# A change to a kernel

A Trainium2 kernel in raw Bass. Each change is traced through the code before it is run; then its result is given, and at the end why.

## The inputs

From the reference program:

~~~python
D_MODEL = 2048
BATCH = 1
SEQ = 256
DEPTH = 1
D_MIX = D_MODEL
D_ATTN = D_MIX // 2
D_SSM = D_MIX - D_ATTN
HEAD_DIM = 64
N_Q_HEADS = D_ATTN // HEAD_DIM
N_KV_HEADS = 2
Q_PER_KV = N_Q_HEADS // N_KV_HEADS
D_KV = N_KV_HEADS * HEAD_DIM
WINDOW = 128
BLOCK = 128
NUM_BUCKETS = 32
MAX_DISTANCE = 128
SSM_GROUP = 16
N_SSM_GROUPS = D_SSM // SSM_GROUP
SSM_STATE = 64
DT_MIN = 0.001
DT_MAX = 0.1
N_EXPERT_GROUPS = 4
EXPERTS_PER_GROUP = 8
TOP_K = 2
D_FF_EXPERT = 512
D_IN_PROJ = D_ATTN + 2 * D_KV + D_SSM
EPS = 1e-6
NEG_INF = -1e30
kernel_name = "hymba_swa_s5_hiermoe_block"
_drawn_inputs = setup_inputs
def setup_inputs(seed: int = 0) -> dict:
    key = jax.random.key(seed)
    ks = jax.random.split(key, 32)
    f32 = jnp.float32
    nrm = lambda k, shape, scale: jax.random.normal(k, shape, f32) * scale
    L = DEPTH
    G, P, HG = N_SSM_GROUPS, SSM_STATE, SSM_GROUP
    NG, E, F = N_EXPERT_GROUPS, EXPERTS_PER_GROUP, D_FF_EXPERT
    lam_im = (jnp.pi * jnp.arange(P, dtype=f32))[None, None, :] + nrm(ks[6], (L, G, P), 0.01)
    log_dt = jax.random.uniform(ks[7], (L, G), f32, math.log(DT_MIN), math.log(DT_MAX))
    return {
        "x": nrm(ks[0], (BATCH, SEQ, D_MODEL), 1.0),
        "rel_bias_table": nrm(ks[1], (NUM_BUCKETS, N_Q_HEADS), 0.5),
        "g_norm_mix": 1.0 + nrm(ks[2], (L, D_MODEL), 0.02),
        "w_in": nrm(ks[3], (L, D_MODEL, D_IN_PROJ), D_MODEL ** -0.5),
        "attn_sinks": nrm(ks[4], (L, N_Q_HEADS), 0.5),
        "lam_re": -0.5 + nrm(ks[5], (L, G, P), 0.01),
        "lam_im": lam_im,
        "log_dt": log_dt,
        "ssm_b_re": nrm(ks[8], (L, G, P, HG), (2.0 * HG) ** -0.5),
        "ssm_b_im": nrm(ks[9], (L, G, P, HG), (2.0 * HG) ** -0.5),
        "ssm_c_re": nrm(ks[10], (L, G, HG, P), (2.0 * P) ** -0.5),
        "ssm_c_im": nrm(ks[11], (L, G, HG, P), (2.0 * P) ** -0.5),
        "ssm_d": nrm(ks[12], (L, G, HG), 1.0),
        "w_glu": nrm(ks[13], (L, D_SSM, D_SSM), D_SSM ** -0.5),
        "b_glu": nrm(ks[14], (L, D_SSM), 0.02),
        "g_attn_out": 1.0 + nrm(ks[15], (L, D_ATTN), 0.02),
        "g_ssm_out": 1.0 + nrm(ks[16], (L, D_SSM), 0.02),
        "w_out": nrm(ks[17], (L, D_MIX, D_MODEL), D_MIX ** -0.5),
        "g_norm_ffn": 1.0 + nrm(ks[18], (L, D_MODEL), 0.02),
        "w_router_group": nrm(ks[19], (L, D_MODEL, NG), D_MODEL ** -0.5),
        "b_router_group": nrm(ks[20], (L, NG), 0.01),
        "w_router_expert": nrm(ks[21], (L, NG, D_MODEL, E), D_MODEL ** -0.5),
        "b_router_expert": nrm(ks[22], (L, NG, E), 0.01),
        "w_gate": nrm(ks[23], (L, NG, E, D_MODEL, F), D_MODEL ** -0.5),
        "w_up": nrm(ks[24], (L, NG, E, D_MODEL, F), D_MODEL ** -0.5),
        "w_down": nrm(ks[25], (L, NG, E, F, D_MODEL), F ** -0.5),
        "g_final": 1.0 + nrm(ks[26], (D_MODEL,), 0.02),
    }
def setup_inputs(seed=0):
    import zlib
    import numpy as np
    out = dict(_drawn_inputs(seed))
    spreads = {}
    factors = {'attn_sinks': 3.529,
     'lam_re': 8.0,
     'b_glu': 6.556,
     'g_attn_out': 4.316,
     'g_ssm_out': 4.005,
     'g_norm_ffn': 3.786,
     'b_router_group': 4.876,
     'b_router_expert': 7.642,
     'g_final': 2.902}
    for name, (base, spread) in spreads.items():
        noise = np.random.default_rng([zlib.crc32(name.encode()), seed]).standard_normal(out[name].shape)
        drawn = base * np.exp(spread * noise) if base else spread * noise
        out[name] = __import__('jax').numpy.asarray(drawn.astype(out[name].dtype))
    for name, factor in factors.items():
        out[name] = (out[name] * factor).astype(out[name].dtype)
    return out
~~~

## The kernel

This version passes the check below. Parts that the changes do not touch are left out, as marked.

~~~python
from contextlib import ExitStack
import concourse.bass as bass
from concourse import mybir
F32 = mybir.dt.float32
F32R = mybir.dt.float32r
I32 = mybir.dt.int32
ALU = mybir.AluOpType
ACT = mybir.ActivationFunctionType
AX = mybir.AxisListType.X
P = 128
D, T, TB = 2048, 256, 2
DC = D // P
NH, HD = 16, 64
W = 128
G, SC, NS = 64, 16, 64
NPAIR = G // 2
Q = 4
NCH = T // Q
HP = NPAIR // 2
NE, NG, EG, FF = 32, 4, 8, 512
SLOTS = 2 * T
CAP = 64
XMAX = SLOTS // CAP
PADDED = SLOTS + CAP
RING, SLOT = 6, 4096
PRE = 2
N_WIN, N_GLU, N_OUT = 9, 2, 8
NPRE = N_WIN + N_GLU + N_OUT
EPS = 1e-6
NEG = -1e30
PI = 3.14159265358979
MAGIC = 12582912.0
TWO_PI_HI = 6.28125
TWO_PI_LO = 2 * PI - TWO_PI_HI
def bcast(ap, axis, n):
    v = ap.unsqueeze(axis)
    shape = list(v.shape)
    shape[axis] = n
    return v.broadcast_to(shape)
class Count:
    def __init__(self, sem):
        self.sem, self.n = sem, 0
    def inc(self, ins, by=1):
        self.n += by
        ins.then_inc(self.sem, by)
        return self.n
def hymba_block(nc, a, out):
    with ExitStack() as ctx:
        def sem(name):
            return ctx.enter_context(nc.semaphore(name))
        with nc.sbuf_tensor("ring_mem", [P, RING * SLOT], F32) as ring_mem, \
                nc.sbuf_tensor("arena", [P, 2 * 9216 + 2 * 4096], F32) as arena:
            pass
        def over(name, floats, dt=F32):
            return ctx.enter_context(nc.sbuf_tensor(name, [P, floats], dt))
# ... lines 56 to 62 left out
        psum = ctx.enter_context(nc.psum_tensor("psum", [P, 8, 512], F32))
        skew = nc.dram_tensor("bias_skew", [NH, P, 384], F32, kind="Internal")
# ... lines 65 to 74 left out
        def small(name, shape, dt=F32):
            return ctx.enter_context(nc.sbuf_tensor(name, [P] + shape, dt))
        ssm_params = ctx.enter_context(nc.sbuf_tensor("ssm_params", [P, 42 * NPAIR], F32))
        at = [0]
        def param(*shape):
            n = 1
            for k in shape:
                n *= k
            v = ssm_params[:, at[0]:at[0] + n]
            at[0] += n
            return v.rearrange("p (k j) -> p k j", k=shape[0]) if len(shape) > 1 else v
# ... lines 86 to 108 left out
        BP = (M0 + 2048, BP1)
# ... lines 110 to 139 left out
        x1_squares = view(M0 + 2048, [TB, D])
        sel = view(R2, [TB, SLOTS])
        sel_r = sel_part[:, :].rearrange("p (b n) -> p b n", b=TB)
        selw = view(R2 + 1024, [TB, SLOTS])
        wrow = view(R2 + 3072, [PADDED])
        keep = R2 + 3072 + PADDED
        hs = view(rt, [DC, CAP])
        gated_h = view(R2 + 1024, [FF])
        hid = view(R2 + 1536, [4, CAP])
        wmask = view(R2 + 1792, [CAP])
        g_fin = view(M0 + 9216, [D])
        result = view(M0 + 9216 + 2048, [TB, D])
        slot_row = view(R2 + 2560, [2, T])
        place = view(M0 + 9216 + 6144, [T])
        sgate = view(M0 + 4096, [8, T])
        ysq = view(M0 + 6144, [8, T])
        attn_sq = view(M0 + 8192, [8, T])
        ssm = view(R2 + 2048, [8, T])
        ssm_rs = view(M0 + 1024, [T])
        y_first = view(M0 + 7168, [4, T])
        ident, ones = small("ident", [P]), small("ones", [P])
        g_mix, g_ffn = small("g_mix", [DC]), small("g_ffn", [DC])
        g_attn, g_ssm = small("g_attn", [8]), small("g_ssm", [8])
        d_skip, b_glu = small("d_skip", [8]), small("b_glu", [8])
        sinks, b_rt = small("sinks", [NH]), small("b_rt", [NG + NE])
        lam_r, lam_i, dt = param(NPAIR), param(NPAIR), param(NPAIR)
        pw_r, pw_i = param(Q + 1, NPAIR), param(Q + 1, NPAIR)
        rev_r, rev_i = param(Q, NPAIR), param(Q, NPAIR)
        e_r, e_i = param(6, NPAIR), param(6, NPAIR)
        mag, ang, rot, sn, cs, c1, c2, c3, c4 = (param(NPAIR) for _ in range(9))
        y_rows = ssm_params[:, 0:2 * 512].rearrange("p (b n) -> p b n", b=2)
        slot_diag = ssm_params[:, 0:512].rearrange("p (k b n) -> p k b n", k=2, b=TB)
        stat = small("stat", [32])
        mxs, sums, recs, esink = ([small(f"{n}{k}", [2, 2]) for k in range(2)] for n in ("mxs", "sums", "recs", "esink"))
        tok_sq = small("tok_sq", [TB, N_OUT])
        landed = [sem(f"ring{k}_landed") for k in range(RING)]
        consumed = sem("ring_consumed")
        x_in, x_again = [sem("x_in0"), sem("x_in1")], sem("x_again")
        small_in, ssm_in, t5_in = sem("small_in"), sem("ssm_in"), sem("t5_in")
        router_in, gfin_in = sem("router_in"), sem("gfin_in")
        const_ready = sem("const_ready")
        pool_self = sem("pool_self")
        dve, act = sem("dve_self"), sem("act_self")
        x_sq = sem("x_sq")
        h_ready = sem("h_ready")
        xT_t, xT_out, rstd_mm, hT_ready = sem("xT_t"), sem("xT_out"), sem("rstd_mm"), sem("hT_ready")
        proj_out = sem("proj_out")
        table_ready, row_done, row_out, row_dma = sem("table_ready"), sem("row_done"), sem("row_out"), sem("row_dma")
        bias_in = sem("bias_in")
        ssm_mag, ssm_sin = sem("ssm_mag"), sem("ssm_sin")
        dt_ready, ang_ready = sem("dt_ready"), sem("ang_ready")
        u4_ready, u4_act = sem("u4_ready"), sem("u4_act")
        bp_ready, cp_ready = sem("bp_ready"), sem("cp_ready")
        bt_t, bt_out = sem("bt_t"), sem("bt_out")
        toep_zero, toep_mm, toep_out = sem("toep_zero"), sem("toep_mm"), sem("toep_out")
        v_mm, v_read = sem("v_mm"), sem("v_read")
        w_ready, y_mm, y_out = sem("w_ready"), sem("y_mm"), sem("y_out")
        sc_mm, sc_read, sc_ready = sem("sc_mm"), sem("sc_read"), sem("sc_ready")
        probs = sem("probs")
        normed, pt_t, pt_out, pv_mm, pv_out = (sem(n) for n in ("normed", "pt_t", "pt_out", "pv_mm", "pv_out"))
        asq_ready, asq_mm, asq_rt, attn_out = (sem(n) for n in ("asq_ready", "asq_mm", "asq_rt", "attn_out"))
        gelu_in, gelu_out = sem("gelu_in"), sem("gelu_out")
        glu_mm, glu_sig, ssq_ready, ssq_mm, ssq_rt, ssm_out = (sem(n) for n in (
            "glu_mm", "glu_sig", "ssq_ready", "ssq_mm", "ssq_rt", "ssm_out"))
        mix_hi_ready, mix_lo_ready, w_hi_ready, w_lo_ready = (sem(n) for n in (
            "mix_hi_ready", "mix_lo_ready", "w_hi_ready", "w_lo_ready"))
        x1_out, x1_sq, x1_rt, h2_ready = (sem(n) for n in (
            "x1_out", "x1_sq", "x1_rt", "h2_ready"))
        x1_t, x1T_out, router_mm = sem("x1_t"), sem("x1T_out"), sem("router_mm")
        logit, gexp, eexp = sem("logit"), sem("gexp"), sem("eexp")
# ... lines 210 to 224 left out
        itab = ctx.enter_context(nc.sbuf_tensor("itab", [P, 80], I32))
        base_i, xexp_i, xbase_i, nx_i = itab[:, 0:32], itab[:, 32:40], itab[:, 40:48], itab[:, 48:49]
        rs = lambda o, shape: view(rt + o, shape)
        lg = rs(0, [TB, NG + NE])
        iota_s = view(R2 + 2048, [SLOTS])
        rev_iota = small("rev_iota", [NE])
        iota_e = small("iota_e", [NE])
# ... lines 232 to 249 left out
        rowf = view(keep + 296, [3, XMAX])
        y_tmp = view(R2 + 3072, [SLOTS])
        iota_e2 = view(keep + 264, [NE])
        tri = view(keep + 136, [P])
# ... lines 254 to 256 left out
        def glu_rows(k):
            return a["w_glu"].rearrange("(c p) n -> p c n", p=P)[:, :, 512 * k:512 * (k + 1)]
        proj_bank = lambda n: n % 2 if n < 6 else 0
        GLU_BANKS = (0, 1, 4, 5)
        GATHER_BANKS = (4, 5, 6, 7, 0, 1)
        W_IN_COLS = [1280 + 256 * k for k in range(4)] + [1024] + [256 * k for k in range(4)]
        def slot3(k, chunks):
            return ring[k].rearrange("p (c n) -> p c n", c=chunks)
        GATE_A, UP_A, GATE_B, UP_B, DOWN_A, DOWN_B = range(6)
        ring_of = lambda k: (PRE + k) % RING
        def expert_source(k, e):
            e1 = bass.ds(e, 1)
            if k in (GATE_A, GATE_B):
                return a["w_gate"].rearrange("e (p c) f -> e p c f", p=P)[e1, :, 8 * (k == GATE_B):8 * (k == GATE_B) + 8, :]
            if k in (UP_A, UP_B):
                return a["w_up"].rearrange("e (p c) f -> e p c f", p=P)[e1, :, 8 * (k == UP_B):8 * (k == UP_B) + 8, :]
            return a["w_down"].rearrange("e (p c) d -> e p c d", p=P)[e1, :, 2 * (k == DOWN_B):2 * (k == DOWN_B) + 2, :]
        @block.sync
        def _(sp):
            for b in range(TB):
                sp.dma_start(x1[:, b, :], a["x"][P * b:P * (b + 1), :]).then_inc(x_in[b], 16)
            def room(n):
                if n - PRE >= N_WIN + N_GLU:
                    sp.wait_ge(w_lo_ready, 2 * (n - PRE - N_WIN - N_GLU) + 2)
                elif n >= PRE:
                    sp.wait_ge(consumed, n - PRE + 1)
# ... lines 283 to 292 left out
            for k in range(N_OUT):
# ... lines 294 to 297 left out
                if k == 0:
                    sp.wait_ge(gelu_in, 2)
                    sp.wait_ge(sc_mm, 8)
                    for b in range(TB):
                        sp.dma_start(x1[:, b, :], a["x"][P * b:P * (b + 1), :]).then_inc(x_again, 16)
            def fetch(e, block_no, first=False):
                for k in range(RING):
                    if first:
                        if k == 0:
                            sp.wait_ge(consumed, NPRE)
                    else:
                        sp.wait_ge(consumed, NPRE + RING * (block_no - 1) + k + 1)
                    chunks = 2 if k >= DOWN_A else 8
                    sp.dma_start(slot3(ring_of(k), chunks), expert_source(k, e)).then_inc(landed[ring_of(k)], 16)
# ... lines 312 to 314 left out
            sp.wait_ge(routed, 1)
            nx = sp.value_load(nx_i[0:1, :], min_val=0, max_val=XMAX - 1)
            with sp.If(nx > 0):
                with sp.Fori(0, nx) as j:
                    e = sp.value_load(xexp_i[0:1, bass.ds(j, 1)], min_val=0, max_val=NE - 1)
                    fetch(e, j + NE)
            for b in range(TB):
# ... lines 322 to 325 left out
        def _(pool):
            me = Count(pool_self)
            def link(ins):
                pool.wait_ge(pool_self, me.inc(ins))
            link(pool.memset(ident[:, :], 0.0))
            pool.affine_select(out=ident[:, :], in_=ident[:, :], compare_op=ALU.not_equal, fill=1.0, base=0,
                               pattern=[[-1, P]], channel_multiplier=1).then_inc(const_ready, 1)
            pool.memset(ones[:, :], 1.0).then_inc(const_ready, 1)
            pool.iota(iota_e[:, :], pattern=[[1, NE]], base=0, channel_multiplier=0,
                      allow_small_or_imprecise_dtypes=True).then_inc(const_ready, 1)
            pool.iota(rev_iota[:, :], pattern=[[-1, NE]], base=NE, channel_multiplier=0,
                      allow_small_or_imprecise_dtypes=True).then_inc(const_ready, 1)
            for m in (bbar_r, bbar_i, cp_r, cp_i, bp_r[0], bp_i[0], toep, bp_r[1], bp_i[1]):
# ... lines 339 to 342 left out
            for k in range(4):
                pool.dma_start(bias[:, 4 * k:4 * k + 4, :],
                               bass.AP(tensor=skew, offset=4 * k * P * 384 + P - 1,
                                       ap=[[383, P], [P * 384, 4], [1, 2 * W]])).then_inc(bias_in, 16)
            pool.wait_ge(proj_out, 4)
# ... lines 348 to 358 left out
            link(pool.memset(tri[:, :], 1.0))
            pool.affine_select(out=tri[:, :], in_=tri[:, :], compare_op=ALU.is_gt, fill=0.0, base=0,
                               pattern=[[1, P]], channel_multiplier=-1).then_inc(const_ready, 1)
            pool.iota(iota_s[:, :], pattern=[[1, SLOTS]], base=0, channel_multiplier=0,
                      allow_small_or_imprecise_dtypes=True).then_inc(logit, 1)
            pool.iota(iota_c[:, :], pattern=[[1, CAP]], base=0, channel_multiplier=0,
                      allow_small_or_imprecise_dtypes=True).then_inc(logit, 1)
            pool.memset(wrow[:, SLOTS:PADDED], 0.0).then_inc(logit, 1)
            pool.wait_ge(router_mm, 1)
            for half in range(2):
                pool.wait_ge(logit, 3 + half)
                pool.iota(row_in[64 * half:64 * half + 64, :], pattern=[[0, 1]], base=0, channel_multiplier=1,
                          allow_small_or_imprecise_dtypes=True).then_inc(logit, 1)
            pool.wait_ge(logit, 5)
            for k in range(4):
                q4 = lambda m: m.rearrange("p b (q c) -> p b q c", c=DC)[:, :, :, 4 * k:4 * k + 4]
                pool.wait_ge(hi_ready, TB)
                pool.tensor_tensor(q4(h2_lo), q4(h2), q4(h2_hi), ALU.subtract).then_inc(lo_ready, 1)
            pool.memset(h_sorted[:, :, SLOTS:PADDED], 0.0).then_inc(zeroed, 1)
            pool.wait_ge(routed, 1)
            pool.memset(gated_h[0:64, :], 0.0).then_inc(zeroed, 1)
            pool.wait_ge(zeroed, 1)
            def window(base):
                pool.tensor_copy(hs[:, :, :], h_sorted[:, :, bass.ds(base, CAP)]).then_inc(hs_ready, 1)
            base = pool.value_load(base_i[0:1, 0:1], min_val=0, max_val=SLOTS)
            for k in range(4):
                cs4 = slice(4 * k, 4 * k + 4)
                pool.wait_ge(gather_act, 4 * k + 4)
                last = pool.tensor_copy(hs[:, cs4, :], h_sorted[:, cs4, bass.ds(base, CAP)])
            last.then_inc(hs_ready, 1)
            with pool.Fori(1, NE) as e:
                base = pool.value_load(base_i[0:1, bass.ds(e, 1)], min_val=0, max_val=SLOTS)
                pool.wait_ge(consumed, RING * e + (NPRE + 4 - RING))
                window(base)
            nx = pool.value_load(nx_i[0:1, :], min_val=0, max_val=XMAX - 1)
            with pool.If(nx > 0):
                with pool.Fori(0, nx) as j:
                    base = pool.value_load(xbase_i[0:1, bass.ds(j, 1)], min_val=0, max_val=SLOTS)
                    pool.wait_ge(consumed, RING * j + (NPRE + 4 + RING * (NE - 1)))
                    window(base)
        @block.scalar
        def _(sc):
            nc_s = nc.scalar
            me = Count(act)
            def link(ins):
                sc.wait_ge(act, me.inc(ins))
            sc.dma_start(table[0:32, :], a["table"]).then_inc(t5_in, 16)
            sc.dma_start(onehot[0:33, :], a["onehot"]).then_inc(t5_in, 16)
            for name, tile in (("g_mix", g_mix), ("g_ffn", g_ffn), ("g_attn", g_attn), ("g_ssm", g_ssm),
                               ("d_skip", d_skip), ("b_glu", b_glu)):
                sc.dma_start(tile[:, :], a[name]).then_inc(small_in, 16)
            sc.dma_start(lam_r[:, :], a["lam_re"]).then_inc(ssm_in, 16)
            sc.dma_start(lam_i[:, :], a["lam_im"]).then_inc(ssm_in, 16)
            for g in range(2):
                sc.dma_start(dt[64 * g:64 * g + 64, :], a["log_dt"][g:g + 1, :].partition_broadcast(64)).then_inc(ssm_in, 16)
            for name, tile in (("b_re", braw_r), ("b_im", braw_i), ("c_re", craw_r), ("c_im", craw_i)):
                sc.dma_start(tile[:, :, :], a[name]).then_inc(ssm_in, 16)
            sc.dma_start(sinks[:, :], a["sinks"].partition_broadcast(P)).then_inc(small_in, 16)
            sc.dma_start(b_rt[:, :], a["b_router"].partition_broadcast(P)).then_inc(small_in, 16)
            sc.wait_ge(row_done, 1)
            nc_s.copy(bias_row[0:NH, :], psum[0:NH, 7, 0:384]).then_inc(row_out, 1)
            for b in range(TB):
                sc.wait_ge(x_in[b], 16)
                nc_s.activation(x_squares[b], x1[:, b, :], ACT.Square, accum_out=stat[:, b:b + 1]).then_inc(x_sq, 1)
            sc.wait_ge(h_ready, 1)
            nc_s.activation(stat[:, 4:6], stat[:, 2:4], ACT.Sqrt).then_inc(x_sq, 1)
            sc.wait_ge(ssm_in, 16 * 8)
            nc_s.activation(dt[:, :], dt[:, :], ACT.Exp).then_inc(dt_ready, 1)
            sc.wait_ge(ssm_mag, 1)
            nc_s.activation(mag[:, :], mag[:, :], ACT.Exp).then_inc(ssm_mag, 1)
            sc.wait_ge(ang_ready, 1)
            nc_s.activation(sn[:, :], ang[:, :], ACT.Sin).then_inc(ssm_sin, 1)
            nc_s.activation(cs[:, :], ang[:, :], ACT.Sin, scale=0.5).then_inc(ssm_sin, 1)
            for n in range(4):
                sc.wait_ge(consumed, n + 1)
                nc_s.copy(uT[:, 2 * n:2 * n + 2, :], psum[:, n % 2, :].rearrange("p (a b) -> p a b", a=2)).then_inc(proj_out, 1)
            sc.wait_ge(proj_out, 4)
            for q in range(2, 4):
                for s in range(Q):
                    nc_s.copy(u4v[32 * s:32 * s + 32, q], uTs[32 * q:32 * q + 32, s]).then_inc(u4_act, 1)
            def kv_piece():
                sc.wait_ge(consumed, 5)
                for half in range(2):
                    for g in range(2):
                        link(nc_s.copy(kk[64 * half:64 * half + 64, g, :], psum[64 * g:64 * g + 64, 0, 0:T]))
                nc_s.copy(vv[:, :, :], psum[:, 0, T:2 * T].rearrange("p (a b) -> p a b", a=2)).then_inc(proj_out, 1)
            def transposed_b(half):
                if half == 1:
                    sc.wait_ge(w_ready, 1)
                for k in range(8):
                    sc.wait_ge(bt_t, 8 * half + k + 1)
                    dst = (bt_r if k % 2 == 0 else bt_i)[:, 4 * (k // 2):4 * (k // 2) + 4, :]
                    nc_s.copy(dst, psum[:, 2 + k % 4, :].rearrange("p (a b) -> p a b", a=4)).then_inc(bt_out, 1)
            def toeplitz(half):
                sc.wait_ge(toep_zero, half + 1)
                sc.wait_ge(toep_mm, half + 1)
                tv = toep.rearrange("p (k i) t c -> p i k t c", i=4)
                for i in range(4):
                    src = psum[32 * i:32 * i + 32, 6 if half == 0 else 0, :].rearrange("p (k t c) -> p k t c", k=4, t=Q)
                    for s in range(Q):
                        nc_s.copy(tv[32 * s:32 * s + 32, i, :, s:Q, :].rearrange("p k t c -> p k (t c)"),
                                  src[:, :, 0:Q - s, :].rearrange("p k t c -> p k (t c)")).then_inc(toep_out, 1)
            def q_pieces(n0, n1):
                for n in range(n0, n1):
                    sc.wait_ge(consumed, n + 1)
                    c = 2 * (n - 5)
                    nc_s.mul(qT[:, c:c + 2, :], psum[:, proj_bank(n), :].rearrange("p (a b) -> p a b", a=2), HD ** -0.5).then_inc(proj_out, 1)
            def ssm_outputs(half):
                sc.wait_ge(y_mm, half + 1)
                bank = 6 if half == 0 else 2
                src = psum[:, bank:bank + 2, :].rearrange("p b (c q t) -> p q (b c) t", q=4, t=NCH)
                y = y_first if half == 0 else ssm[:, 4:8, :]
                for q in range(4):
                    for t in range(Q):
                        dst = y[32 * q:32 * q + 32, :, :].rearrange("p c (t s) -> p s c t", s=Q)[:, t]
                        nc_s.copy(dst, src[32 * t:32 * t + 32, q]).then_inc(y_out, 1)
            def exps(b):
                sc.wait_ge(sc_ready, b + 1)
                s2, m2, a2, e2 = scores[b % 3], mxs[b % 2], sums[b % 2], esink[b % 2]
                for h in range(2):
                    nc_s.activation(s2[:, h, 0:W], s2[:, h, 0:W], ACT.Exp, bias=m2[:, h, 0:1], accum_out=a2[:, h, 0:1]).then_inc(probs, 1)
                    nc_s.activation(s2[:, h, W:3 * W], s2[:, h, W:3 * W], ACT.Exp, bias=m2[:, h, 1:2], accum_out=a2[:, h, 1:2]).then_inc(probs, 1)
                nc_s.activation(e2[:, :, :], e2[:, :, :], ACT.Exp).then_inc(probs, 1)
            def probs_back(b):
                for h in range(2):
                    sc.wait_ge(pt_t, 2 * b + h + 1)
                    nc_s.copy(scores[b % 3][:, h, :], psum[:, 6 + h, 0:3 * W]).then_inc(pt_out, 1)
            def attn_rows(b):
                sc.wait_ge(pv_mm, b + 1)
                nc_s.copy(attnT[:, b, :], psum[:, 1, 0:T]).then_inc(pv_out, 1)
            def gelu(half):
                sc.wait_ge(gelu_in, half + 1)
                ys = ssm[:, 4 * half:4 * half + 4, :]
                nc_s.activation(ys, ys, ACT.Gelu_apprx_tanh).then_inc(gelu_out, 1)
            kv_piece()
            transposed_b(0)
            toeplitz(0)
            q_pieces(5, 7)
            transposed_b(1)
            ssm_outputs(0)
            for b in range(10):
                if b < 8:
                    exps(b)
                if b in (2, 4):
                    q_pieces(6 + b // 2, 7 + b // 2)
                if b == 7:
                    toeplitz(1)
                if b == 8:
                    gelu(0)
                if 1 <= b < 9:
                    probs_back(b - 1)
                if b >= 2:
                    attn_rows(b - 2)
            ssm_outputs(1)
            gelu(1)
            sc.wait_ge(asq_mm, 2)
            nc_s.activation(attn_rs[:, :], attn_rs[:, :], ACT.Sqrt).then_inc(asq_rt, 1)
            def split_weights(k):
                n = N_WIN + N_GLU + k
                sc.wait_ge(landed[n % PRE], 16 * (n // PRE + 1))
                if k >= 2:
                    sc.wait_ge(consumed, n - 1)
                for i in range(2):
                    half = slice(8 * i, 8 * i + 8)
                    nc_s.copy(w_hi[k % 2][:, half, :], slot3(n % PRE, DC)[:, half, :]).then_inc(w_hi_ready, 1)
            for i in range(2):
# ... lines 525 to 548 left out
            for c in (c for c in range(DC) if c // 2 % 2 == 0):
                sc.wait_ge(x1_t, c // 2 + 1)
                nc_s.activation(x1T[:, c, :], psum[:, c // 2, T * (c % 2):T * (c % 2) + T], ACT.Copy, scale=g_ffn[:, c:c + 1]).then_inc(x1T_out, 1)
            sc.wait_ge(router_mm, 1)
            for b in range(TB):
# ... lines 554 to 558 left out
            for c in range(DC):
                sc.wait_ge(gather_mm, c + 1)
                nc_s.activation(h_sorted[:, c, 0:SLOTS], psum[:, GATHER_BANKS[c % 6], :], ACT.Copy, scale=g_ffn[:, c:c + 1]).then_inc(gather_act, 1)
            sc.wait_ge(gather_mm, DC)
            sc.dma_start(g_fin[:, :], a["g_final"].partition_broadcast(P)).then_inc(gfin_in, 16)
            def expert(block_no):
                sc.wait_ge(consumed, RING * block_no + (NPRE + 4))
                nc_s.activation(gated_h[64:128, :], psum[0:64, 0, :], ACT.Silu).then_inc(silu_ready, 1)
                sc.wait_ge(consumed, RING * block_no + (NPRE + 6))
                nc_s.copy(y_rows[:, 0, :], psum[:, 2, :]).then_inc(y_copied, 1)
            with sc.Fori(0, NE) as e:
                expert(e)
            sc.wait_ge(routed, 1)
            nx = sc.value_load(nx_i[0:1, :], min_val=0, max_val=XMAX - 1)
            with sc.If(nx > 0):
                with sc.Fori(0, nx) as j:
                    expert(j + NE)
            for b in range(TB):
                sc.wait_ge(summed, 8 * nx + (8 * NE - 4 + 4 * b))
                nc_s.activation(result[:, b, :], x1[:, b, :], ACT.Square, accum_out=stat[:, 24 + b:25 + b]).then_inc(fin_sq, 1)
                sc.wait_ge(fin_rt, b + 1)
                nc_s.activation(stat[:, 28 + b:29 + b], stat[:, 26 + b:27 + b], ACT.Sqrt).then_inc(fin_sq, 1)
        @block.vector
        def _(v):
            me = Count(dve)
            nv = nc.vector
            def link(ins):
                v.wait_ge(dve, me.inc(ins))
            TT, TS, STT = nv.tensor_tensor, nv.tensor_scalar, nv.scalar_tensor_tensor
            v.wait_ge(t5_in, 32)
            nv.memset(table[32:33, :], NEG).then_inc(table_ready, 1)
            for c in range(DC):
                v.wait_ge(xT_t, c // 2 + 1)
                nv.tensor_copy(hT[:, c, :], psum[:, c // 2, T * (c % 2):T * (c % 2) + T]).then_inc(xT_out, 1)
            v.wait_ge(x_sq, 2)
            TS(stat[:, 2:4], stat[:, 0:2], 1.0 / D, EPS, ALU.mult, ALU.add).then_inc(h_ready, 1)
            v.wait_ge(x_sq, 3)
            link(nv.reciprocal(stat[:, 6:8], stat[:, 4:6]))
            v.wait_ge(const_ready, 1)
            for b in range(TB):
                TS(rstd_diag[:, b, :], ident[:, :], stat[:, 6 + b:7 + b], None, ALU.mult).then_inc(h_ready, 1)
            v.wait_ge(small_in, 16 * 8)
            v.wait_ge(xT_out, DC)
            v.wait_ge(rstd_mm, 1)
            for c in range(DC):
                STT(hT[:, c, :], hT[:, c, :], g_mix[:, c:c + 1], psum[:, 7, 0:T], ALU.mult, ALU.mult).then_inc(hT_ready, 1)
            v.wait_ge(dt_ready, 1)
            TT(mag[:, :], lam_r[:, :], dt[:, :], ALU.mult).then_inc(ssm_mag, 1)
            link(TT(ang[:, :], lam_i[:, :], dt[:, :], ALU.mult))
            link(TS(c1[:, :], ang[:, :], 1.0 / (2 * PI), MAGIC, ALU.mult, ALU.add))
            link(TS(c1[:, :], c1[:, :], MAGIC, None, ALU.subtract))
            link(STT(ang[:, :], c1[:, :], -TWO_PI_HI, ang[:, :], ALU.mult, ALU.add))
            link(STT(ang[:, :], c1[:, :], -TWO_PI_LO, ang[:, :], ALU.mult, ALU.add))
            TS(ang[:, :], ang[:, :], 3.1415925, -3.1415925, ALU.min, ALU.max).then_inc(ang_ready, 1)
            v.wait_ge(ssm_sin, 2)
            v.wait_ge(ssm_mag, 2)
            link(TT(cs[:, :], cs[:, :], cs[:, :], ALU.mult))
            link(TS(cs[:, :], cs[:, :], -2.0, 1.0, ALU.mult, ALU.add))
            link(nv.memset(pw_r[:, 0, :], 1.0))
            link(nv.memset(pw_i[:, 0, :], 0.0))
            link(TT(pw_r[:, 1, :], mag[:, :], cs[:, :], ALU.mult))
            link(TT(pw_i[:, 1, :], mag[:, :], sn[:, :], ALU.mult))
            def cmul(or_, oi, ar, ai, br, bi, t1, t2):
                link(TT(t1, ai, bi, ALU.mult))
                link(TT(t2, ar, bi, ALU.mult))
                link(TT(oi, ai, br, ALU.mult))
                link(TT(or_, ar, br, ALU.mult))
                link(TT(or_, or_, t1, ALU.subtract))
                link(TT(oi, oi, t2, ALU.add))
            for k in range(2, Q + 1):
                cmul(pw_r[:, k, :], pw_i[:, k, :], pw_r[:, k - 1, :], pw_i[:, k - 1, :], pw_r[:, 1, :], pw_i[:, 1, :],
                     c1[:, :], c2[:, :])
            for k in range(Q):
# ... lines 632 to 669 left out
                    def steps(m):
                        return bcast(m, 2, Q)
                    def chans(m):
                        return bcast(m[ps, :, js].rearrange("p k j -> p j k"), 3, SC)
# ... lines 674 to 698 left out
            def turn_tables(half):
                js = slice(HP * half, HP * half + HP)
                if half == 0:
                    v.wait_ge(bp_ready, 4)
                else:
                    v.wait_ge(w_ready, 1)
                link(nv.memset(cos_t[:, :, 0:1], 1.0))
                link(nv.memset(sin_t[:, :, 0:1], 0.0))
                for k in range(6):
                    n = 1 << k
                    er, ei = bcast(e_r[:, k, js], 2, n), bcast(e_i[:, k, js], 2, n)
                    c0, s0 = cos_t[:, :, 0:n], sin_t[:, :, 0:n]
                    c1_, s1_ = cos_t[:, :, n:2 * n], sin_t[:, :, n:2 * n]
                    link(TT(turn_a[:, :, 0:n], s0, ei, ALU.mult))
                    link(TT(turn_b[:, :, 0:n], c0, ei, ALU.mult))
                    link(TT(c1_, c0, er, ALU.mult))
                    link(TT(s1_, s0, er, ALU.mult))
                    link(TT(c1_, c1_, turn_a[:, :, 0:n], ALU.subtract))
                    link(TT(s1_, s1_, turn_b[:, :, 0:n], ALU.add))
            def scan(half):
                js = slice(HP * half, HP * half + HP)
                zr0, zi0, ta0, tb0 = z_r[half], z_i[half], tmp_a[half], tmp_b[half]
                v.wait_ge(v_mm, half + 1)
                link(nv.memset(zr0[:, :, 0:1], 0.0))
                link(nv.memset(zi0[:, :, 0:1], 0.0))
                vr = psum[:, 2:4, :].rearrange("p b (j c) -> p (b j) c", c=NCH)[:, :, 0:NCH - 1]
                vi = psum[:, 4:6, :].rearrange("p b (j c) -> p (b j) c", c=NCH)[:, :, 0:NCH - 1]
                co, si = cos_t[:, :, 1:NCH], sin_t[:, :, 1:NCH]
                zr, zi, ta, tb = (m[:, :, 1:NCH] for m in (zr0, zi0, ta0, tb0))
                link(TT(zr, vr, co, ALU.mult))
                link(TT(ta, vi, si, ALU.mult))
                link(TT(zi, vi, co, ALU.mult))
                TT(tb, vr, si, ALU.mult).then_inc(v_read, 1)
                v.wait_ge(v_read, half + 1)
                link(TT(zr, zr, ta, ALU.add))
                link(TT(zi, zi, tb, ALU.subtract))
                link(nv.memset(decay[:, :, 0:1], 0.0))
                link(nv.tensor_copy(decay[:, :, 1:NCH], bcast(mag[:, js], 2, NCH - 1)))
                flat = lambda m: m.rearrange("p j c -> p (j c)")
                link(nv.tensor_tensor_scan(flat(ta0), flat(decay), flat(zr0), 0.0, ALU.mult, ALU.add))
                link(nv.tensor_tensor_scan(flat(tb0), flat(decay), flat(zi0), 0.0, ALU.mult, ALU.add))
                link(TT(zr0, ta0, cos_t, ALU.mult))
                link(TT(decay, tb0, sin_t, ALU.mult))
                link(TT(zr0, zr0, decay, ALU.subtract))
                link(TT(zi0, ta0, sin_t, ALU.mult))
                link(TT(decay, tb0, cos_t, ALU.mult))
                TT(zi0, zi0, decay, ALU.add).then_inc(w_ready, 1)
            def maxima(b):
                v.wait_ge(sc_mm, b + 1)
                if b == 0:
                    v.wait_ge(bias_in, 64)
                if b >= 3:
                    v.wait_ge(pv_mm, b - 2)
                hs2 = slice(2 * b, 2 * b + 2)
                bank, s2, m2 = psum[:, 2 + 2 * (b % 2):4 + 2 * (b % 2), :], scores[b % 3], mxs[b % 2]
                link(TT(s2[:, :, 0:W], bank[:, :, 0:W], bias[:, hs2, W:2 * W], ALU.add))
                TT(s2[:, :, W:3 * W], bank[:, :, W:3 * W], bias[:, hs2, :], ALU.add).then_inc(sc_read, 1)
                v.wait_ge(sc_read, b + 1)
                link(nv.tensor_reduce(m2[:, :, 0], s2[:, :, 0:W], AX, ALU.max))
                link(nv.tensor_reduce(m2[:, :, 1], s2[:, :, W:3 * W], AX, ALU.max))
                sk = bcast(sinks[:, hs2], 2, 2)
                link(TT(m2[:, :, :], m2[:, :, :], sk, ALU.max))
                link(TT(esink[b % 2][:, :, :], sk, m2[:, :, :], ALU.subtract))
                TS(m2[:, :, :], m2[:, :, :], -1.0, None, ALU.mult).then_inc(sc_ready, 1)
            def normalise(b):
                s2, a2, r2 = scores[b % 3], sums[b % 2], recs[b % 2]
                v.wait_ge(probs, 5 * (b + 1))
                link(TT(a2[:, :, :], a2[:, :, :], esink[b % 2][:, :, :], ALU.add))
                link(nv.reciprocal(r2[:, :, :], a2[:, :, :]))
                for h in range(2):
                    TS(s2[:, h, 0:W], s2[:, h, 0:W], r2[:, h, 0:1], None, ALU.mult).then_inc(normed, 1)
                    TS(s2[:, h, W:3 * W], s2[:, h, W:3 * W], r2[:, h, 1:2], None, ALU.mult).then_inc(normed, 1)
            def skip(half):
                v.wait_ge(y_out, 16 * (half + 1))
                if half == 0:
                    v.wait_ge(consumed, N_WIN)
                for c in range(4 * half, 4 * half + 4):
                    y = y_first[:, c, :] if half == 0 else ssm[:, c, :]
                    ins = STT(ssm[:, c, :], uT[:, c, :], d_skip[:, c:c + 1], y, ALU.mult, ALU.add)
                    if c % 4 < 3:
                        link(ins)
                    else:
                        ins.then_inc(gelu_in, 1)
            spare = view(M0 + 16384, [HP, Q, SC])
            def square(c):
                v.wait_ge(pv_out, c + 1)
                TT(attn_sq[:, c, :], attnT[:, c, :], attnT[:, c, :], ALU.mult).then_inc(asq_ready, 1)
            input_matrix(0)
            output_matrix(0, 0)
            output_matrix(0, 1)
            input_matrix(1)
            turn_tables(0)
            scan(0)
            turn_tables(1)
            scan(1)
            for b in range(9):
                if b < 8:
                    maxima(b)
                if b >= 1:
                    normalise(b - 1)
                if b in (1, 3):
                    output_matrix(1, b // 2)
                if b == 6:
                    skip(0)
                if b >= 3:
                    square(b - 3)
            square(6)
            square(7)
            skip(1)
            v.wait_ge(asq_mm, 1)
            TS(attn_rs[:, :], psum[:, 6, 0:T], 1.0 / (NH * HD), EPS, ALU.mult, ALU.add).then_inc(asq_mm, 1)
            v.wait_ge(asq_rt, 1)
            link(nv.reciprocal(attn_rs[:, :], attn_rs[:, :]))
            for c in range(8):
                STT(mixT[:, c, :], attnT[:, c, :], g_attn[:, c:c + 1], attn_rs[:, :], ALU.mult, ALU.mult).then_inc(attn_out, 1)
            def mix_rest(c0, n, count):
                v.wait_ge(mix_hi_ready, count)
                TT(mix_lo[:, c0:c0 + n, :], mixT[:, c0:c0 + n, :], mix_hi[:, c0:c0 + n, :], ALU.subtract).then_inc(mix_lo_ready, 1)
            def weights_rest(k):
                n = N_WIN + N_GLU + k
                v.wait_ge(landed[n % PRE], 16 * (n // PRE + 1))
                for i in range(2):
                    half = slice(8 * i, 8 * i + 8)
                    v.wait_ge(w_hi_ready, 2 * k + i + 1)
                    TT(w_lo[k % 2][:, half, :], slot3(n % PRE, DC)[:, half, :], w_hi[k % 2][:, half, :], ALU.subtract
                       ).then_inc(w_lo_ready, 1)
            for i in range(2):
# ... lines 826 to 837 left out
            for c in range(8):
                STT(mixT[:, 8 + c, :], sgate[:, c, :], g_ssm[:, c:c + 1], ssm_rs[:, :], ALU.mult, ALU.mult).then_inc(ssm_out, 1)
            for i in range(4):
                mix_rest(8 + 2 * i, 2, 3 + i)
# ... lines 842 to 852 left out
            for c in (c for c in range(DC) if c // 2 % 2 == 1):
                v.wait_ge(x1_t, c // 2 + 1)
                TS(x1T[:, c, :], psum[:, c // 2, T * (c % 2):T * (c % 2) + T], g_ffn[:, c:c + 1], None, ALU.mult).then_inc(x1T_out, 1)
            v.wait_ge(x1_sq, TB * N_OUT + 1)
            link(nv.reciprocal(stat[:, 22:24], stat[:, 20:22]))
# ... lines 858 to 862 left out
            def first_max(dst, src, m, tmp, n):
                link(nv.tensor_reduce(m, src, AX, ALU.max))
                link(TT(tmp, src, bcast(m, 2, n), ALU.is_equal))
                r = bcast(rev_iota[:, 0:n], 1, TB)
                link(TT(tmp, tmp, r, ALU.mult))
                link(nv.tensor_reduce(slot_t[:, :, 0], tmp, AX, ALU.max))
                link(TT(dst, r, bcast(slot_t[:, :, 0], 2, n), ALU.is_equal))
# ... lines 870 to 893 left out
            link(TT(nxt[:, :], base_end[:, :], counts[:, :], ALU.subtract))
            link(nv.tensor_copy(base_i[:, :], nxt[:, :]))
            link(TT(slot_e[:, :, :], psum[:, 1, 64:64 + TB * NE].rearrange("p (b e) -> p b e", b=TB), bcast(nxt[:, :], 1, TB), ALU.add))
            for k in range(2):
# ... lines 898 to 938 left out
            link(TT(rowf[:, 2, :], rowf[:, 2, :], rowf[:, 1, :], ALU.add))
            link(nv.tensor_copy(xbase_i[:, :], rowf[:, 2, :]))
            v.wait_ge(wrow_mm, 1)
            link(nv.tensor_copy(wrow[:, 0:SLOTS], psum[:, 2, :]))
            link(TS(row_of[:, :], nxt[:, :], row_in[:, :], None, ALU.add))
            link(TS(row_of_x[:, :], rowf[:, 2, :], row_in[:, :], None, ALU.add))
# ... lines 945 to 948 left out
            v.wait_ge(routed, 1)
            def expert(block_no, base, limit, row):
                TS(place[:, :], slot_row[:, 0, :], row, None, ALU.is_equal).then_inc(place_ready, 1)
                v.wait_ge(place_ready, 2 * block_no + 1)
                STT(place[:, :], slot_row[:, 1, :], row, place[:, :], ALU.is_equal, ALU.add).then_inc(place_ready, 1)
                STT(wmask[:, :], iota_c[:, :], limit, wrow[:, bass.ds(base, CAP)], ALU.is_lt, ALU.mult).then_inc(mask_ready, 1)
                v.wait_ge(silu_ready, block_no + 1)
                TT(gated_h[64:128, :], psum[64:128, 0, :], gated_h[64:128, :], ALU.mult).then_inc(gated, 1)
                v.wait_ge(hidT_mm, block_no + 1)
                v.wait_ge(mask_ready, block_no + 1)
                TT(hid[:, :, :], psum[:, 1, :].rearrange("p (m t) -> p m t", m=4)[:, :, P - CAP:P], bcast(wmask[:, :], 1, 4),
                   ALU.mult).then_inc(hid_ready, 1)
                v.wait_ge(consumed, RING * block_no + (NPRE + 6))
                nv.tensor_copy(y_rows[:, 1, :], psum[:, 3, :]).then_inc(y_copied2, 1)
                for b in range(TB):
                    for n in range(4):
                        v.wait_ge(comb_mm, 8 * block_no + (4 * b + n + 1))
                        xs = x1[:, b, 512 * n:512 * n + 512]
                        TT(xs, psum[:, 4 + n, :], xs, ALU.add).then_inc(summed, 1)
            with v.Fori(0, NE) as e:
                base = v.value_load(base_i[0:1, bass.ds(e, 1)], min_val=0, max_val=SLOTS)
                expert(e, base, counts[:, bass.ds(e, 1)], row_of[:, bass.ds(e, 1)])
            nx = v.value_load(nx_i[0:1, :], min_val=0, max_val=XMAX - 1)
            with v.If(nx > 0):
                with v.Fori(0, nx) as j:
                    base = v.value_load(xbase_i[0:1, bass.ds(j, 1)], min_val=0, max_val=SLOTS)
                    expert(j + NE, base, xlim[:, bass.ds(j, 1)], row_of_x[:, bass.ds(j, 1)])
            for b in range(TB):
                v.wait_ge(fin_sq, 2 * b + 1)
# ... lines 978 to 984 left out
        def _(pe):
# ... lines 986 to 1005 left out
            def take():
                n = piece[0]
                piece[0] += 1
                k = n % PRE
                pe.wait_ge(landed[k], 16 * (n // PRE + 1))
                return ring[k]
# ... lines 1012 to 1054 left out
            def ssm_inject(half):
                pe.wait_ge(u4_ready, 8)
                pe.wait_ge(u4_act, 8)
                pe.wait_ge(bt_out, 8 * half + 8)
                for part, bt in enumerate((bt_r, bt_i)):
                    for j in range(HP):
                        last = mm(psum[:, 2 + 2 * part + j // 8, NCH * (j % 8):NCH * (j % 8) + NCH], bt[:, j, :],
                                  u4[:, HP * half + j, :], start=True, stop=True)
                last.then_inc(v_mm, 1)
# ... lines 1064 to 1086 left out
            def attn_transposes(b):
                if b == 0:
                    pe.wait_ge(y_out, 16)
                for h in range(2):
                    pe.wait_ge(normed, 4 * b + 2 * h + 2)
                    for i in range(3):
                        last = tr(psum[:, 6 + h, W * i:W * i + W], scores[b % 3][:, h, W * i:W * i + W], ident[:, :])
                    last.then_inc(pt_t, 1)
# ... lines 1095 to 1131 left out
            def glu(w, c, k0, k1):
                for k in range(k0, k1):
                    last = mm(psum[:, GLU_BANKS[c % 4], 0:T], w[:, k, P * (c % 4):P * (c % 4) + P], ssm[:, k, :],
                              start=(k == 0), stop=(k == 7))
                return last
# ... lines 1137 to 1197 left out
            pe.wait_ge(const_ready, 14)
            mm(psum[:, 1, 0:NE], ones[:, :], both[:, 0, :], start=True, stop=False)
            mm(psum[:, 1, 0:NE], ones[:, :], both[:, 1, :], start=False, stop=True)
            mm(psum[:, 1, 64:64 + NE], tri[:, :], both[:, 0, :], start=True, stop=True)
            mm(psum[:, 1, 96:96 + NE], tri[:, :], both[:, 1, :], start=True, stop=False)
            mm(psum[:, 1, 96:96 + NE], ones[:, :], both[:, 0, :], start=False, stop=True).then_inc(count_mm, 1)
            pe.wait_ge(sel_ready, 2)
            pe.wait_ge(hi_ready, TB)
            h2_split = [m.rearrange("p b (q c) -> p b c q", c=DC) for m in (h2_hi, h2_lo)]
            for c in range(DC):
                if c % 4 == 0:
                    pe.wait_ge(lo_ready, c // 4 + 1)
                if c >= 6:
                    pe.wait_ge(gather_act, c - 5)
                for k, m in enumerate(h2_split):
                    for b in range(TB):
                        last = mm(psum[:, GATHER_BANKS[c % 6], :], m[:, b, c, :], sel_r[:, b, :], start=(k == b == 0), stop=(k == b == 1))
                last.then_inc(gather_mm, 1)
                if c == 7:
                    pe.wait_ge(selw_ready, 2)
                    mm(psum[:, 2, :], ones[:, :], selw[:, 0, :], start=True, stop=False)
                    mm(psum[:, 2, :], ones[:, :], selw[:, 1, :], start=False, stop=True).then_inc(wrow_mm, 1)
                    pe.wait_ge(diag_ready, 4)
                    for k in range(2):
                        for b in range(TB):
                            last = mm(psum[:, 3, T * k + P * b:T * k + P * b + P], ones[:, :], slot_diag[:, k, b, :],
                                      start=True, stop=True)
                    last.then_inc(slots_mm, 1)
            pe.wait_ge(gather_act, DC)
            pe.wait_ge(routed, 1)
            pe.wait_ge(zeroed, 1)
            def expert(block_no, base):
                def weights(k):
                    pre = 16 * len([m for m in range(NPRE) if m % PRE == ring_of(k)]) if ring_of(k) < PRE else 0
                    pe.wait_ge(landed[ring_of(k)], 16 * block_no + (pre + 16))
                    return ring[ring_of(k)]
                pe.wait_ge(hs_ready, block_no + 1)
                for half, (kg, ku) in enumerate(((GATE_A, UP_A), (GATE_B, UP_B))):
                    wg = weights(kg).rearrange("p (c n) -> p c n", c=8)
                    wu = weights(ku).rearrange("p (c n) -> p c n", c=8)
                    for c in range(8):
                        st, sp_ = half == 0 and c == 0, half == 1 and c == 7
                        g = mm(psum[0:64, 0, :], hs[:, 8 * half + c, :], wg[:, c, :], start=st, stop=sp_)
                        u = mm(psum[64:128, 0, :], hs[:, 8 * half + c, :], wu[:, c, :], start=st, stop=sp_)
                    g.then_inc(consumed, 1)
                    u.then_inc(consumed, 1)
                pe.wait_ge(gated, block_no + 1)
                gv = gated_h[:, :].rearrange("p (q c) -> p c q", c=4)
                for c in range(4):
                    last = tr(psum[:, 1, P * c:P * c + P], gv[:, c, :], ident[:, :])
                last.then_inc(hidT_mm, 1)
                pe.wait_ge(hid_ready, block_no + 1)
                for half, k in enumerate((DOWN_A, DOWN_B)):
                    w = weights(k).rearrange("p (c n) -> p c n", c=2)
                    for c in range(2):
                        for n in range(4):
                            last = mm(psum[64 * (n % 2):64 * (n % 2) + 64, 2 + n // 2, :], hid[:, 2 * half + c, :],
                                      w[:, c, 512 * n:512 * n + 512], start=(half == 0 and c == 0), stop=(half == 1 and c == 1))
                    last.then_inc(consumed, 1)
                pe.wait_ge(y_copied, block_no + 1)
                pe.wait_ge(y_copied2, block_no + 1)
                pe.wait_ge(place_ready, 2 * block_no + 2)
                for b in range(TB):
                    for n in range(4):
                        if b > 0:
                            pe.wait_ge(summed, 8 * block_no + (4 * (b - 1) + n + 1))
                        ps = slice(64 * (n % 2), 64 * (n % 2) + 64)
                        mm(psum[:, 4 + n, :], place[ps, P * b:P * b + P], y_rows[ps, n // 2, :],
                           start=True, stop=True).then_inc(comb_mm, 1)
            with pe.Fori(0, NE) as e:
                base = pe.value_load(base_i[0:1, bass.ds(e, 1)], min_val=0, max_val=SLOTS)
                expert(e, base)
            nx = pe.value_load(nx_i[0:1, :], min_val=0, max_val=XMAX - 1)
            with pe.If(nx > 0):
                with pe.Fori(0, nx) as j:
                    base = pe.value_load(xbase_i[0:1, bass.ds(j, 1)], min_val=0, max_val=SLOTS)
                    expert(j + NE, base)
def t5_onehot():
    import math
    import numpy as np
    buckets, half = 32, 16
    oh = np.zeros((buckets + 1, 3 * W), np.float32)
    for m in range(3 * W):
        n = 2 * W - 1 - m
        if not 0 <= n < W:
            oh[buckets, m] = 1.0
        elif n < half:
            oh[n, m] = 1.0
        else:
            oh[min(buckets - 1, half + int(math.log(n / half) / math.log(W / half) * half)), m] = 1.0
    return oh
def kernel(**inputs):
    import numpy as np
    import concourse.bacc as bacc
    from concourse.bass_utils import run_bass_kernel_spmd
    x = {k: np.asarray(v) for k, v in inputs.items()}
    col = lambda v: v.reshape(P, -1)
    chan = lambda v: v.reshape(-1, P).T
    state = lambda v: v.reshape(NPAIR, P).T
    arrays = {
        "x": x["x"].reshape(T, D), "table": x["rel_bias_table"], "onehot": t5_onehot(),
        "g_mix": col(x["g_norm_mix"]), "g_ffn": col(x["g_norm_ffn"]), "g_attn": chan(x["g_attn_out"]),
        "g_ssm": chan(x["g_ssm_out"]), "d_skip": chan(x["ssm_d"]), "b_glu": chan(x["b_glu"]),
        "lam_re": state(x["lam_re"]), "lam_im": state(x["lam_im"]), "log_dt": x["log_dt"].reshape(NPAIR, 2).T,
        "b_re": x["ssm_b_re"].reshape(NPAIR, P, SC).transpose(1, 0, 2),
        "b_im": x["ssm_b_im"].reshape(NPAIR, P, SC).transpose(1, 0, 2),
        "c_re": x["ssm_c_re"].reshape(NPAIR, 2, SC, NS).transpose(1, 3, 0, 2).reshape(P, NPAIR, SC),
        "c_im": x["ssm_c_im"].reshape(NPAIR, 2, SC, NS).transpose(1, 3, 0, 2).reshape(P, NPAIR, SC),
# ... lines 1306 to 1315 left out
    for name, v in arrays.items():
        v = np.ascontiguousarray(v)
        feed[f"in_{name}"] = v
        aps[name] = nc.dram_tensor(f"in_{name}", v.shape, mybir.dt.from_np(v.dtype), kind="ExternalInput").ap()
    out = nc.dram_tensor("out_block", (T, D), F32, kind="ExternalOutput").ap()
# ... lines 1321 to 1324 left out
~~~

## The check

Each version is built for the chip and then run in the instruction-level simulator with its race detector on. The run must end, and the outputs must be finite and agree with the reference within bounds. A version can fail by a data race, a semaphore race, a deadlock, NaN or inf, wrong values, a read of memory that it has not written, or a refusal by the build. The simulator fills memory that was never written with NaN and refuses most reads of bytes that still belong to an earlier tile. The race detector takes semaphore waits and drains, with what follows from them, as order. Queue order serves between TensorE's matmuls and transposes, except in the row-tile case below; on another engine it does not order a compute instruction's write after an earlier compute instruction's read, whatever the distance. It also counts as data races, when nothing orders them, two engines on one PSUM bank and 32-partition quadrant, reads included; two matmuls from different row tiles of one tiling mode into one bank and quadrant; and two Pool instructions in which different Q7 cores both read or both write the same 16 partitions, the cores being counted from each operand's start partition. A wait on an engine's compute instruction covers its earlier compute instructions. Most reads of SBUF or PSUM bytes last written under another tensor's name are refused, padding included.

## Change 1, to the kernel above

~~~diff
--- before.py
+++ after.py
@@ -175,7 +175,7 @@
         landed = [sem(f"ring{k}_landed") for k in range(RING)]
         consumed = sem("ring_consumed")
         x_in, x_again = [sem("x_in0"), sem("x_in1")], sem("x_again")
-        small_in, ssm_in, t5_in = sem("small_in"), sem("ssm_in"), sem("t5_in")
+        g_mix_in, small_in, ssm_in, t5_in = sem("g_mix_in"), sem("small_in"), sem("ssm_in"), sem("t5_in")
         router_in, gfin_in = sem("router_in"), sem("gfin_in")
         const_ready = sem("const_ready")
         pool_self = sem("pool_self")
@@ -402,9 +402,10 @@
             me = Count(act)
             def link(ins):
                 sc.wait_ge(act, me.inc(ins))
+            sc.dma_start(g_mix[:, :], a["g_mix"]).then_inc(g_mix_in, 16)
             sc.dma_start(table[0:32, :], a["table"]).then_inc(t5_in, 16)
             sc.dma_start(onehot[0:33, :], a["onehot"]).then_inc(t5_in, 16)
-            for name, tile in (("g_mix", g_mix), ("g_ffn", g_ffn), ("g_attn", g_attn), ("g_ssm", g_ssm),
+            for name, tile in (("g_ffn", g_ffn), ("g_attn", g_attn), ("g_ssm", g_ssm),
                                ("d_skip", d_skip), ("b_glu", b_glu)):
                 sc.dma_start(tile[:, :], a[name]).then_inc(small_in, 16)
             sc.dma_start(lam_r[:, :], a["lam_re"]).then_inc(ssm_in, 16)
@@ -597,7 +598,7 @@
             v.wait_ge(const_ready, 1)
             for b in range(TB):
                 TS(rstd_diag[:, b, :], ident[:, :], stat[:, 6 + b:7 + b], None, ALU.mult).then_inc(h_ready, 1)
-            v.wait_ge(small_in, 16 * 8)
+            v.wait_ge(g_mix_in, 16)
             v.wait_ge(xT_out, DC)
             v.wait_ge(rstd_mm, 1)
             for c in range(DC):
@@ -1226,7 +1227,7 @@
             pe.wait_ge(gather_act, DC)
             pe.wait_ge(routed, 1)
             pe.wait_ge(zeroed, 1)
-            def expert(block_no, base):
+            def expert(block_no):
                 def weights(k):
                     pre = 16 * len([m for m in range(NPRE) if m % PRE == ring_of(k)]) if ring_of(k) < PRE else 0
                     pe.wait_ge(landed[ring_of(k)], 16 * block_no + (pre + 16))
@@ -1265,13 +1266,11 @@
                         mm(psum[:, 4 + n, :], place[ps, P * b:P * b + P], y_rows[ps, n // 2, :],
                            start=True, stop=True).then_inc(comb_mm, 1)
             with pe.Fori(0, NE) as e:
-                base = pe.value_load(base_i[0:1, bass.ds(e, 1)], min_val=0, max_val=SLOTS)
-                expert(e, base)
+                expert(e)
             nx = pe.value_load(nx_i[0:1, :], min_val=0, max_val=XMAX - 1)
             with pe.If(nx > 0):
                 with pe.Fori(0, nx) as j:
-                    base = pe.value_load(xbase_i[0:1, bass.ds(j, 1)], min_val=0, max_val=SLOTS)
-                    expert(j + NE, base)
+                    expert(j + NE)
 def t5_onehot():
     import math
     import numpy as np
~~~

### Trace

1. The diff, hunk by hunk.
 - Semaphore line: one new name, `g_mix_in`, beside `small_in`, `ssm_in`, `t5_in`.
 - Scalar prologue: the DMA into `g_mix` becomes the first on that queue and increments `g_mix_in` by 16. The `small_in` loop loses its `g_mix` entry.
 - Vector: `v.wait_ge(small_in, 16 * 8)` becomes `v.wait_ge(g_mix_in, 16)`, ahead of the `hT` products.
 - TensorE `expert`: the parameter `base` goes.
 - TensorE loops: the `value_load` of `base_i` and that of `xbase_i` go; `nx` is still loaded.

2. The new semaphore. The printed list holds roughly a hundred names, and some are left out. The Trainium skill's overview gives 256 hardware semaphores per NeuronCore, of which some are reserved. One more is small growth. It has one incrementer, 16 from one DMA, and one printed waiter at 16. Neither a second increment nor a clear touches it, so a wait at exactly the full count cannot be met by another source. This closes.

3. The moved DMA. `g_mix` is `small("g_mix", [DC])`, a `[128, 16]` F32 tensor of its own. The source is `a["g_mix"]`, `col(x["g_norm_mix"])`, 128 by 16. The writer comes first on the scalar queue, under the same name. The reader is `STT(hT[:, c, :], hT[:, c, :], g_mix[:, c:c + 1], psum[:, 7, 0:T], ...)` for c = 0, 7, 15, each after `v.wait_ge(g_mix_in, 16)`. The skill's DMA page says that only the full 16 means that all data landed, and 16 is waited for. The read of `g_mix` is ordered.

4. The PE loads. Does the body of `expert` use `base`? Its lines index `ring`, `hs`, `gated_h`, `hid`, `place` and `y_rows`; the waits use `block_no` only. `base` appears nowhere in it. For e = 0 the first wait is `hs_ready >= 1`; for e = 31 it is 32; in the extra loop `expert(j + NE)` starts at 33. These are as before. Did the removed loads order anything? They were reads of `base_i` and `xbase_i`, which the vector engine writes before the `routed` wait, and no semaphore was incremented by them. The `nx_i` load still stands after `pe.wait_ge(routed, 1)`. Both removed reads leave cleanly.

5. The count on `small_in`. Before: six tiles in the loop (`g_mix`, `g_ffn`, `g_attn`, `g_ssm`, `d_skip`, `b_glu`), then `sinks` and `b_rt`, that is 8 DMAs and 128. After: five plus two, 7 DMAs and 112. The removed wait was for 128, the full count of the old set. Is there any printed wait on `small_in` left? In the sync, Pool, scalar and vector code as printed there is none; the only one was the line that the diff replaces. A left-out wait for 128 could never be met now. Nothing printed shows one.

6. What the removed wait covered. It stood on the vector engine before the first `hT` product and so ordered all eight tiles for every later vector instruction, and for other engines through vector semaphores. The seven remaining tiles now need another wait. The readers, in program order:
 - `sinks`: in `maxima(b)`, `sk = bcast(sinks[:, hs2], 2, 2)`, read by `TT(m2, m2, sk, ALU.max)` and by the `esink` subtract.
 - `d_skip`: in `skip(0)`, called at b = 6.
 - `g_attn`: the eight `mixT` products after `asq_rt`.
 - `g_ssm`: the products into `mixT[:, 8 + c, :]`.
 - `g_ffn`: scalar `x1T` copies and the vector ones, then the scalar copies into `h_sorted`.
 - `b_glu` and `b_rt`: their reads lie in left-out lines.

7. Does some other wait order the `sinks` DMA before `maxima(0)`? Its waits are `v.wait_ge(sc_mm, 1)` and `v.wait_ge(bias_in, 64)`, then links on `dve` and `sc_read`.
 - `bias_in` is posted by the Pool queue's four DMAs from `skew`; those bytes have nothing to do with `sinks`.
 - `sc_mm` comes from score matmuls, which depend on `qT` and `kk`. These come from scalar copies of `psum`, and those from `hT` and `g_mix`. The chain includes a scalar instruction issued after the `sinks` DMA was issued.
 
 Could that scalar instruction carry the DMA's completion? A wait on an engine's instruction covers its earlier compute instructions, but a DMA completes at its own semaphore. The skill's DMA page says that completion is not FIFO per issuing engine and that the ordering available is the completion semaphore. The scalar queue itself never waits on `small_in`.

8. Could `ssm_in` stand in? `sc.wait_ge(ssm_in, 16 * 8)` covers `lam_r`, `lam_i`, two `dt` halves and four raw matrices, exactly eight DMAs on another semaphore. `sinks` is issued after these, so even a FIFO queue would not help. For `d_skip`, issued before them, the same page denies that a later DMA's semaphore speaks for an earlier one. `t5_in` at 32 covers `table` and `onehot`, but none of the seven remaining tiles.

9. Effect on values. By the time of `maxima(0)` most of the projection and two scans have run, so the small `sinks` load has very likely landed. NaN from unwritten memory is then unlikely; the fault is in order. The DMA writes `sinks` `[128, 16]` and the vector engine reads columns 0:2 for b = 0, 6:8 for b = 3 and 14:16 for b = 7, all unordered with that write. The same holds for `d_skip` at c = 0 in `skip(0)` and for `g_attn` at c = 0.

10. Left-out lines. `input_matrix`, `output_matrix` and the score routines are partly left out; the verdict rests on the printed lines, where the sole wait on `small_in` is gone. A surviving wait for the old total of 128 would hang instead, the smaller alternative.

11. Weighing. The `g_mix` path, the semaphore and the PE edit hold. The certain fault on every schedule is that seven DMAs lost their only printed completion wait, met first at `sinks` in `maxima(0)`, a write and a read that nothing orders. The forecast is a data race reported by the detector, with correct values otherwise probable.

Verdict before the run: it fails with a data race (chance of passing: 4 in 100).

### Result

The version failed with a data race.

~~~text
RaceCondition: Single-core race (core 0)
READ(sinks) without proper synchronization with prior op WRITE(sinks) that updates small_in to 96, but this READ only waited on small_in >= 80. The prior op is SDMA packets on HWDGE queue of Activation (qActDynamicHW) engines 0,1,2,3,4,5,6,7,8,9,10,11,12,13,14,15 (#16 on engine 0).
Prior Instruction I-425 : ACT DMACopy out=[dt.float32@sinks_set:[[16, 128], [1, 16]]] in=[dt.float32@in_sinks_set:[[0, 128], [1, 16]]] queue=qActDynamicHW mode=Copy oob_is_err=True cce_op=AluOpType.bypass single_packet=False ant_dge_precooked=True  update:S[small_in]+=16
Current Instruction I-1477 : DVE TensorTensor wait:S[dve_self]>=249 out=[dt.float32@mxs0_set:[[4, 128], [1, 4]]] in=[dt.float32@mxs0_set:[[4, 128], [1, 4]], dt.float32@sinks_set:[[16, 128], [1, 2], [0, 2]]] op=AluOpType.max  update:S[dve_self]++1
~~~

## Trying a fix

Step 7 found this fault. I-1477 is the `ALU.max` over `sinks` in `maxima(0)`; I-425 is the sixth of seven `small_in` DMAs, reaching 96, while only 80 is ordered. The full 112 before `maxima(0)` also precedes the printed `skip`, `mixT` and `x1T` reads from step 6.

~~~diff
--- before.py
+++ after.py
@@ -749,4 +749,5 @@
                 if b == 0:
                     v.wait_ge(bias_in, 64)
+                    v.wait_ge(small_in, 16 * 7)
                 if b >= 3:
                     v.wait_ge(pv_mm, b - 2)
~~~

Five loop DMAs plus `sinks` and `b_rt` give exactly 112, so the wait can be met and covers every tile. `g_mix` keeps its own semaphore. Scalar reads of `g_ffn`, and likely of `b_glu`, follow vector work issued after `maxima(0)`. The remaining risk is a left-out reader before `maxima(0)`, or a second fault that the first report hid; both look small. Chance of passing: 91 in 100.

The patched version passed the check.

The run confirms that the full 112, waited for before `maxima(0)`, closes the reported race, and that no second fault was hidden; the patched version was not run on a chip. The patch cures the fault. It also holds back `maxima(0)` for `b_rt`, whose reads lie in left-out lines and likely come later, and keeps every part of the change. The words on `b_glu` and on an early left-out reader were guesses at left-out lines, marked as such; the pass contradicts neither.

## Why change 1 failed

The deciding rule comes from the Trainium skill's DMA page: only the full completion count says that the data has landed. Before the change, `v.wait_ge(small_in, 16 * 8)` supplied it for all eight small tiles.

The 80 is named by no printed wait. It likely follows from `sc.wait_ge(ssm_in, 16 * 8)`: those DMAs are issued after `b_glu` and before `sinks`, and the same page says that a semaphore increment lands only after every earlier write from that SDMA engine.

A chip has the same unordered read, so stale `sinks` is possible there, though the long work before it makes it unlikely; not run.

The trace in hindsight. The forecast before the run was right. Step 7 decided it: neither `sc_mm` nor `bias_in` carries the completion of the `sinks` DMA. Its reading of the scalar queue holds for a DMA issued after the last one that is waited for.

Step 8 is false in "the same page denies that a later DMA's semaphore speaks for an earlier one". The page denies it where the later DMA uses fewer engines; a full count from a DMA over all 16 covers earlier writes on them. The ordered 80 fits this, covering `g_ffn` to `b_glu`.

Step 9 is therefore likely false in "The same holds for `d_skip`" and for `g_attn`: their counts, 64 and 32, lie below 80. Steps 6 and 11 overstate in the same way what the seven DMAs lost: the `ssm_in` wait likely still covers the five up to `b_glu`, but not `sinks` and `b_rt`.

Step 10's doubt about a surviving wait for 128 is settled: `small_in` totals 112 in the patched version, and its run ends.

To carry over. When one DMA is moved off a shared semaphore and its wait is narrowed, list every other tile that the old wait covered and find a wait before each reader that orders its DMA. A wait for the full count of a later DMA on the same queue also covers the DMAs issued before it, if it runs on every engine that they use; it never covers those issued after it.
